# A change to a kernel

A Trainium2 kernel in Tile for eight cores. Each change is traced through the code before it is run; then its result is given, and at the end why.

## The inputs

From the reference program:

~~~python
D_MODEL = 2048
BATCH = 1
SEQ = 512
DEPTH = 1
GDN_HEADS = 8
GDN_DK = 128
GDN_DV = 128
GDN_CONV = 4
GDN_CHUNK = 64
GDN_QK = GDN_HEADS * GDN_DK
GDN_V = GDN_HEADS * GDN_DV
GDN_CONV_CH = 2 * GDN_QK + GDN_V
SWA_HEADS = 16
SWA_KV_HEADS = 4
SWA_HEAD_DIM = 64
SWA_WINDOW = 128
SWA_BLOCK = 128
SWA_Q = SWA_HEADS * SWA_HEAD_DIM
SWA_KV = SWA_KV_HEADS * SWA_HEAD_DIM
REL_BUCKETS = 32
REL_MAX_DIST = 128
EPS = 1e-6
IN_SPLITS = (GDN_QK, GDN_QK, GDN_V, GDN_V, GDN_HEADS, GDN_HEADS,
             SWA_Q, SWA_KV, SWA_KV, SWA_Q, D_MODEL, D_MODEL)
IN_COLS = sum(IN_SPLITS)
kernel_name = "hybrid_gdn_swa_gated_merge_block"
_first_inputs = setup_float32
_narrow_inputs = setup_float32
~~~

The reference program's inputs, by name, type and shape, before any split over the cores:

~~~text
x: bfloat16 [1, 512, 2048]
c: bfloat16 [1, 2048]
w_ada: bfloat16 [1, 2048, 6144]
b_ada: bfloat16 [1, 6144]
norm_gain: bfloat16 [1, 2048]
w_in: bfloat16 [1, 2048, 10768]
conv_w: bfloat16 [1, 4, 3072]
a_log: bfloat16 [1, 8]
dt_bias: bfloat16 [1, 8]
gdn_norm_gain: bfloat16 [1, 128]
q_norm_gain: bfloat16 [1, 64]
k_norm_gain: bfloat16 [1, 64]
sinks: bfloat16 [1, 16]
rel_bias: bfloat16 [32, 16]
w_branch_gdn: bfloat16 [1, 1024, 2048]
w_branch_swa: bfloat16 [1, 1024, 2048]
w_out: bfloat16 [1, 2048, 2048]
~~~

## The kernel

This version passes the check below.

~~~python
import math
import numpy as np
import ml_dtypes
import concourse.bass as bass
import concourse.tile as tile
from concourse import mybir
BF = mybir.dt.bfloat16
F32 = mybir.dt.float32
ACT = mybir.ActivationFunctionType
OP = mybir.AluOpType
AX = mybir.AxisListType
GROUPS = [list(range(8))]
NEG = -1e30
EPS = 1e-6
def input_shard_spec():
    return {}
def _bucket(d):
    if d < 16:
        return d
    return min(16 + int(math.log(d / 16.0) / math.log(8.0) * 16), 31)
def _consts():
    p = np.arange(128)
    parts, off, n = {}, {}, 0
    def add(name, a):
        nonlocal n
        parts[name] = a.astype(np.float32)
        off[name] = (n, n + a.shape[1])
        n += a.shape[1]
    add("id", np.eye(128))
    add("anti", np.eye(128)[::-1])
    add("tri", p[:, None] <= p[None, :])
    add("ones", np.ones((128, 128)))
    add("blk", (p[:, None] // 64 == p[None, :] // 64) / 64.0)
    add("mean", np.full((128, 128), 1 / 128.0))
    dup = np.zeros((128, 128))
    dup[np.arange(64), np.arange(64)] = 1
    dup[np.arange(64), 64 + np.arange(64)] = 1
    add("dup", dup)
    sc = np.zeros((128, 128))
    sc[0::32, :] = 1
    add("selq", sc)
    for k in range(7):
        s = 1 << k
        j, i = p[:, None], p[None, :]
        m = (j // (2 * s) == i // (2 * s)) & ((j & s) == 0) & ((i & s) != 0)
        add("lv%d" % k, m.astype(np.float32))
    oh = np.zeros((34, 384))
    for m in range(384):
        d = 255 - m
        if 0 <= d < 128:
            oh[_bucket(d), m] = 1
        else:
            oh[32:34, m] = NEG
    arr = np.concatenate([parts[k] for k in off], axis=1)
    return arr.astype(ml_dtypes.bfloat16), off, oh.astype(ml_dtypes.bfloat16)
def _sel():
    s = np.zeros((8, 128, 2), np.float32)
    for r in range(8):
        for j in range(4):
            s[r, 32 * j + r, 0] = 1
            s[r, 32 * j + 8 + r, 1] = 1
    return s
def kernel(tc, ins, outs):
    nc = tc.nc
    I = ins
    carr, coff, oarr = _consts()
    cdram = nc.inline_tensor(carr, name="constbf")
    sdram = nc.inline_tensor(_sel(), name="constsel")
    odram = nc.inline_tensor(oarr, name="constoh")
    pid = nc.partition_id()
    ds = bass.ds
    w_in = I["w_in"].rearrange("l (k p) c -> p (l k) c", p=128)
    wav = I["w_ada"].rearrange("l (k p) c -> p (l k) c", p=128)
    xv = I["x"].rearrange("b (t p) c -> p (b t) c", p=128)
    SYNC = mybir.DependencyInfo(mybir.DependencyClass.Sync, mybir.DependencyReason.DATA)
    LN2 = math.log(2.0)
    def after(a, b, why):
        tc.add_manual_dep(a.ins, b.ins.name, SYNC, reason=why)
    with (
        tc.sbuf_pool(name="sb", bufs=1) as sb,
        tc.sbuf_pool(name="wk", bufs=2) as wk,
        tc.psum_pool(name="pj", bufs=2) as pj,
        tc.psum_pool(name="gp", bufs=4) as gp,
        tc.psum_pool(name="sp", bufs=2) as sp,
        tc.tile_pool(name="dr", bufs=1, space=bass.MemoryType.DRAM) as dr,
        tc.manual_schedule(engines={mybir.EngineType.Activation, mybir.EngineType.SP, mybir.EngineType.PE, mybir.EngineType.DVE}),
    ):
        def S(name, shape, dt=BF, tag=None):
            return sb.tile(shape, dt, name=name, tag=tag or name)
        def W2(name, shape, dt=BF, tag=None, bufs=None):
            return wk.tile(shape, dt, name=name, tag=tag or name, bufs=bufs)
        clk = {"pe": 0.0, "act": 0.0, "dve": 0.0, "pool": 0.0}
        avail, freed, last, rings = {}, {}, {}, {}
        def nm_(ap):
            return ap.tensor.name
        def ready(x):
            if isinstance(x, (int, float)):
                return clk["pe"] + x
            return max(avail.get(nm_(x), 0.0), freed.get(nm_(x), 0.0))
        def run(eng, cost, outs_, ins_):
            t = max([clk[eng]] + [avail.get(nm_(a), 0.0) for a in ins_] + [freed.get(nm_(a), 0.0) for a in outs_])
            e = t + cost
            clk[eng] = e
            for a in outs_:
                avail[nm_(a)] = max(avail.get(nm_(a), 0.0), e + 0.15)
            for a in list(outs_) + list(ins_):
                last[nm_(a)] = max(last.get(nm_(a), 0.0), e + 0.15)
        def setav(ap, t):
            avail[nm_(ap)] = t
        def lane(n):
            x = 1
            for q in n.shape[1:]:
                x *= q
            return x
        def isap(x):
            return isinstance(x, bass.AP)
        class Eng:
            def __init__(self, e, key):
                self.e, self.key = e, key
            def preload_act_table_set(self, n):
                clk["act"] += 1.3
                return self.e.preload_act_table_set(n)
            def dma_start(self, **kw):
                return self.e.dma_start(**kw)
            def __getattr__(self, name):
                f = getattr(self.e, name)
                def call(*a, **kw):
                    o = [x for k, x in kw.items() if k in ("out", "accum_out") and isap(x)]
                    i = [x for k, x in kw.items() if k not in ("out", "accum_out") and isap(x)]
                    aps = [x for x in a if isap(x)]
                    if "out" not in kw:
                        o.append(aps[0])
                        aps = aps[1:]
                    i += aps
                    n = max(lane(x) for x in o + i) if name == "tensor_reduce" or "accum_out" in kw else lane(o[0])
                    if self.key == "act":
                        c = 0.1 + n * 0.00085 + (0.1 if "accum_out" in kw else 0)
                    elif self.key == "dve":
                        psum = any(nm_(x) in rings.get("psum", ()) for x in o + i)
                        f32 = any(x.dtype == F32 for x in o + i if lane(x) > 8)
                        c = 0.07 + n * (0.00105 if psum or f32 or name == "tensor_reduce" else 0.00055)
                    else:
                        c = 0.1 + n * 0.0021
                    run(self.key, c, o, i)
                    return f(*a, **kw)
                return call
        V, A, G, T = Eng(nc.vector, "dve"), Eng(nc.scalar, "act"), Eng(nc.gpsimd, "pool"), nc.tensor
        def ptile(pool, tag, bufs, name, shape, dt):
            t = pool.tile(list(shape), dt, name=name, tag=tag)
            ring = rings.setdefault(tag, [])
            if len(ring) >= bufs:
                freed[nm_(t[:])] = last.get(ring[-bufs], 0.0)
            ring.append(nm_(t[:]))
            rings.setdefault("psum", set()).add(nm_(t[:]))
            return t
        def PJ(name, shape=(128, 512), dt=F32):
            return ptile(pj, "pj", 2, name, shape, dt)
        def GP(name, shape=(128, 512), dt=F32):
            return ptile(gp, "gp", 4, name, shape, dt)
        def SP(name, shape=(128, 512), dt=F32):
            return ptile(sp, "sp", 2, name, shape, dt)
        def MM(out, lhsT, rhs, start=True, stop=True, **kw):
            run("pe", max(lane(rhs) * 0.000417 * (4 if rhs.dtype == F32 else 1), 0.065), [out], [lhsT, rhs])
            return T.matmul(out, lhsT=lhsT, rhs=rhs, start=start, stop=stop, **kw)
        def TR(out, in_, ident):
            run("pe", 0.07, [out], [in_])
            return T.transpose(out, in_, ident)
        cst = S("cst", [128, carr.shape[1]])
        def C(name):
            a, b = coff[name]
            return cst[:, a:b]
        rA = S("rA", [64, 128])
        rB = S("rB", [16, 128])
        scal = S("scal", [1, 4])
        wada = [S("wada%d" % i, [128, 8, 512], tag="B%d" % i) for i in range(2)]
        bgrow = S("bgrow", [1, 256])
        xp = S("xp", [64, 2048], tag="wbs")
        sel = S("sel", [128, 2], F32)
        relb = S("relb", [32, 2])
        oh = S("oh", [32, 384])
        mk = S("mk", [2, 384])
        epsc = S("epsc", [128, 1], F32)
        cactp = S("cactp", [128, 16, 32])
        wab = S("wab", [128, 16, 32])
        onef = S("onef", [128, 128], F32)
        D = nc.sync.dma_start
        A.preload_act_table_set("natural_log_exp_and_others")
        V.memset(epsc[:], EPS)
        V.memset(cactp[:], 0.0)
        V.memset(rB[:], 0.0)
        V.memset(wab[:], 0.0)
        V.memset(onef[:], 1.0)
        D(out=rA[0:16, :], in_=I["c"].rearrange("o (k p) -> (o k) p", p=128))
        A.dma_start(out=cst[:, 0:128], in_=cdram[:, 0:128])
        D(out=xp[:], in_=I["x"][0, ds(pid * 64, 64), :])
        A.dma_start(out=rA[16:32, :], in_=I["norm_gain"].rearrange("o (k p) -> (o k) p", p=128))
        A.dma_start(out=rA[32:64, :], in_=I["b_ada"][:, 0:4096].rearrange("o (k p) -> (o k) p", p=128))
        wpieces = (0, 4, 8, 12, 14, 16)
        for a, b in zip(wpieces, wpieces[1:]):
            D(out=wada[a // 8][:, a % 8:a % 8 + b - a, :], in_=wav[:, a:b, ds(pid * 512, 512)])
        A.dma_start(out=oh[:], in_=odram[0:32, :])
        A.dma_start(out=mk[:], in_=odram[32:34, :])
        A.dma_start(out=rB[12:13, :], in_=I["gdn_norm_gain"][:, :])
        A.dma_start(out=rB[13:14, 0:64], in_=I["q_norm_gain"][:, :])
        A.dma_start(out=rB[13:14, 64:128], in_=I["q_norm_gain"][:, :])
        A.dma_start(out=rB[14:15, 0:64], in_=I["k_norm_gain"][:, :])
        G.dma_start(out=relb[:], in_=I["rel_bias"][:, ds(pid * 2, 2)])
        for s in range(3):
            G.dma_start(out=rB[4 * s:4 * s + 4, :], in_=I["conv_w"][0, :, ds(pid * 128 + 1024 * s, 128)])
        G.dma_start(out=scal[:, 0:1], in_=I["a_log"][:, ds(pid, 1)])
        G.dma_start(out=scal[:, 1:2], in_=I["dt_bias"][:, ds(pid, 1)])
        G.dma_start(out=scal[:, 2:4], in_=I["sinks"][:, ds(pid * 2, 2)])
        idb = C("id")
        ps = SP("ps_rA", (128, 64), BF)
        TR(ps[:], rA[:], idb[0:64, 0:64])
        cA = S("cA", [128, 64], F32)
        V.tensor_copy(out=cA[:], in_=ps[:])
        ec = S("ec", [128, 16], F32)
        V.tensor_scalar(out=ec[:], in0=cA[:, 0:16], scalar1=-60.0, scalar2=None, op0=OP.max)
        A.activation(ec[:], ec[:], ACT.Exp, scale=-1.0)
        ssx = S("ssx", [64, 4], F32)
        jx = S("jx", [64, 2048], tag="wbg")
        A.activation(jx[:, 0:1088], xp[:, 0:1088], ACT.Square, accum_out=ssx[:, 0:1])
        V.tensor_scalar(out=ec[:], in0=ec[:], scalar1=1.0, scalar2=None, op0=OP.add)
        V.reciprocal(ec[:], ec[:])
        V.tensor_mul(out=cactp[:, :, 0], in0=cA[:, 0:16], in1=ec[:])
        V.scalar_tensor_tensor(out=jx[:, 1088:2048], in0=xp[:, 1088:2048], scalar=1.0, in1=xp[:, 1088:2048], op0=OP.mult, op1=OP.mult, accum_out=ssx[:, 1:2])
        V.tensor_add(out=ssx[:, 2:3], in0=ssx[:, 0:1], in1=ssx[:, 1:2])
        A.activation(ssx[:, 3:4], ssx[:, 2:3], ACT.Ln, scale=1.0 / 2048, bias=epsc[0:64, :])
        A.activation(ssx[:, 3:4], ssx[:, 3:4], ACT.Exp, scale=-0.5)
        V.tensor_scalar(out=xp[:, 0:1024], in0=xp[:, 0:1024], scalar1=ssx[:, 3:4], scalar2=None, op0=OP.mult)
        V.tensor_scalar(out=xp[:, 1024:2048], in0=xp[:, 1024:2048], scalar1=ssx[:, 3:4], scalar2=None, op0=OP.mult)
        pada = GP("ps_ada", (128, 128))
        def ada_mm(k0, k1):
            for k in range(k0, k1):
                for j in range(4):
                    MM(pada[32 * j:32 * j + 32, :], cactp[:, k, :], wada[k // 8][:, k % 8, 128 * j:128 * j + 128], start=k == 0, stop=k == 15, tile_position=(0, 32 * j))
        ada_mm(0, 4)
        xT = S("xT", [128, 16, 64])
        ps = [SP("ps_xT0", (128, 8, 64), BF), GP("ps_xT1", (128, 8, 64), BF)]
        for k in range(16):
            TR(ps[k // 8][:, k % 8, :], xp[:, k * 128:(k + 1) * 128], idb[0:64, 0:64])
        V.tensor_copy(out=xT[:, 0:8, :], in_=ps[0][:])
        A.copy(xT[:, 8:16, :], ps[1][:])
        ada_mm(4, 16)
        adar = S("adar", [128, 2, 128])
        V.tensor_copy(out=adar[:, 0, :], in_=pada[:])
        V.tensor_sub(out=adar[:, 1, :], in0=pada[:], in1=adar[:, 0, :])
        xg = [S("xg%d" % i, [128, 8, 256], tag="A%d" % i) for i in range(4)]
        adag = S("adag", [32, 256])
        with tc.collective(replica_groups=GROUPS, shared_outs=[t[:] for t in xg] + [adag[:]], sems=5, stream="x") as cc:
            def bx(i):
                return cc.remote_dma_broadcast_einops(xg[i][:], xT[:, 4 * i:4 * i + 4, :].rearrange("p k t -> p (k t)"), remote_sem=cc.sems[i], repeat="R p f -> S p R f")
            incs = [bx(0), bx(1)]
            inca = cc.remote_dma_broadcast_einops(adag[:], adar[0:128:32, :, :].rearrange("p h f -> p (h f)"), remote_sem=cc.sems[4], repeat="R p f -> S (R p) f")
            incs += [bx(2), bx(3)]
            trig = list(cc.triggers)
            cc.wait_inc(cc.sems[4], inca, acquire=[adag[:]])
            for i in range(4):
                cc.wait_inc(cc.sems[i], incs[i], acquire=[xg[i][:]])
        WT = {}
        def load_w(name, offs, pieces=1, gates=None):
            w = S("w_" + name, [128, 16, sum(n for _, n in offs)])
            kp = 16 // pieces
            for p_ in range(pieces):
                o = 0
                for off, n in offs:
                    d = D(out=w[:, p_ * kp:(p_ + 1) * kp, o:o + n], in_=w_in[:, p_ * kp:(p_ + 1) * kp, ds(off, n)])
                    if gates is not None:
                        after(d, gates[p_], "weights behind the first exchange")
                    o += n
            WT[name] = w
        NB = 128 * 8
        kvh = pid // 2
        load_w("kv", [(kvh * 64 + 5136, 64), (kvh * 64 + 5392, 64)], pieces=2, gates=[trig[1], trig[4]])
        load_w("qb", [(pid * 128 + 4112, 128)], pieces=2)
        D(out=cst[:, 128:NB], in_=cdram[:, 128:NB])
        load_w("k", [(pid * 128 + 1024, 128)])
        load_w("q", [(pid * 128, 128)])
        D(out=wab[:, :, 0:16], in_=w_in[:, :, 4096:4112])
        D(out=sel[:], in_=sdram[ds(pid, 1), :, :].rearrange("o p c -> p (o c)"))
        D(out=cst[:, NB:], in_=cdram[:, NB:])
        load_w("v", [(pid * 128 + 2048, 128)])
        load_w("zb", [(pid * 128 + 5648, 128)])
        load_w("za", [(pid * 128 + 3072, 128)])
        load_w("gb", [(pid * 256 + 8720, 256)])
        load_w("ga", [(pid * 256 + 6672, 256)])
        wbs = S("wbs", [128, 8, 256])
        D(out=wbs[:], in_=I["w_branch_swa"].rearrange("l (k p) c -> p (l k) c", p=128)[:, :, ds(pid * 256, 256)])
        wbg = S("wbg", [128, 8, 256])
        D(out=wbg[:], in_=I["w_branch_gdn"].rearrange("l (k p) c -> p (l k) c", p=128)[:, :, ds(pid * 256, 256)])
        wga = [S("wga%d" % i, [128, 8, 256], tag="w_" + "kq"[i]) for i in range(2)]
        for i in range(2):
            D(out=wga[i][:], in_=wav[:, 8 * i:8 * i + 8, ds(pid * 256 + 4096, 256)])
        D(out=bgrow[:], in_=I["b_ada"][:, ds(pid * 256 + 4096, 256)])
        wo = [S("wo%d" % i, [128, 8, 256], tag="w_" + ("kv", "qb")[i]) for i in range(2)]
        for i in range(2):
            D(out=wo[i][:], in_=I["w_out"].rearrange("l (k p) c -> p (l k) c", p=128)[:, 8 * i:8 * i + 8, ds(pid * 256, 256)])
        xo = S("xo", [128, 4, 256])
        D(out=xo[:], in_=xv[:, :, ds(pid * 256, 256)])
        pf = SP("pf", (2, 384))
        MM(pf[:], relb[:, :], oh[:])
        Fs = S("Fs", [2, 384])
        V.tensor_add(out=Fs[:], in0=pf[:], in1=mk[:])
        Fd = dr.tile([2, 384], BF, name="Fd")
        G.dma_start(out=Fd[:], in_=Fs[:])
        Br = S("Br", [128, 2, 256])
        fa = Fd[:]
        G.dma_start(out=Br[:], in_=bass.AP(fa.tensor, fa.offset, [[1, 128], [384, 2], [1, 256]]))
        ps = GP("ps_adac", (128, 32))
        MM(ps[:], adag[:, 0:128], idb[0:32, 0:32], start=True, stop=False)
        MM(ps[:], adag[:, 128:256], idb[0:32, 0:32], start=False, stop=True)
        adac = S("adac", [128, 32], F32)
        V.tensor_tensor(out=adac[:], in0=ps[:], in1=cA[:, 32:64], op=OP.add)
        ac = S("ac", [128, 16], F32)
        V.scalar_tensor_tensor(out=ac[:], in0=adac[:, 16:32], scalar=1.0, in1=cA[:, 16:32], op0=OP.add, op1=OP.mult)
        hTs = [S("hT%d" % i, [128, 8, 512], tag="C%d" % i) for i in range(2)]
        for k in range(16):
            src = xg[k // 4][:, :, (k % 4) * 64:(k % 4) * 64 + 64]
            dst = hTs[k // 8][:, k % 8, :].rearrange("p (r t) -> p r t", r=8)
            if k in (1, 4, 7, 10, 14):
                A.activation(dst, src, ACT.Identity, scale=ac[:, k:k + 1], bias=adac[:, k:k + 1])
            else:
                V.tensor_scalar(out=dst, in0=src, scalar1=ac[:, k:k + 1], scalar2=adac[:, k:k + 1], op0=OP.mult, op1=OP.add)
        ps = GP("ps_rB", (128, 16), BF)
        TR(ps[:], rB[:], idb[0:16, 0:16])
        cols = S("cols", [128, 16], F32)
        V.tensor_copy(out=cols[:], in_=ps[:])
        ps = SP("ps_scal", (128, 4))
        scalf = S("scalf", [1, 4], F32)
        V.tensor_copy(out=scalf[:], in_=scal[:])
        MM(ps[:], onef[0:1, :], scalf[:])
        scb = S("scb", [128, 4], F32)
        V.tensor_copy(out=scb[:], in_=ps[:])
        eal = S("eal", [128, 1], F32)
        A.activation(eal[:], scb[:, 0:1], ACT.Exp)
        gq = S("gq", [128, 1], F32)
        V.tensor_scalar(out=gq[:], in0=cols[:, 13:14], scalar1=0.125, scalar2=None, op0=OP.mult)
        gh = S("gh", [128, 1], F32)
        V.tensor_scalar(out=gh[:], in0=cols[:, 12:13], scalar1=0.5, scalar2=None, op0=OP.mult)
        idf = S("idf", [128, 128], F32)
        trif = S("trif", [128, 128], F32)
        selqf = S("selqf", [128, 128], F32)
        diag = S("diag", [128, 12, 128])
        for j in (4, 5, 6, 7, 0, 1, 2, 3):
            V.tensor_scalar(out=diag[:, j, :], in0=idb, scalar1=cols[:, j:j + 1], scalar2=None, op0=OP.mult)
        V.tensor_copy(out=idf[:], in_=idb)
        for j in (8, 9, 10, 11):
            G.tensor_scalar(out=diag[:, j, :], in0=idb, scalar1=cols[:, j:j + 1], scalar2=None, op0=OP.mult)
        G.tensor_copy(out=trif[:], in_=C("tri"))
        G.tensor_copy(out=selqf[:], in_=C("selq"))
        done = set()
        def proj(ps, name, c0=0, t0=0, t1=512):
            w = WT[name]
            setav(w[:], arrive.get(name, 0.0))
            yield [ps[:], w[:]]
            for k in range(16):
                MM(ps[:], w[:, k, c0:c0 + 128], hTs[k // 8][:, k % 8, t0:t1], start=k == 0, stop=k == 15)
                yield []
        R = {}
        th = [S("th%d" % i, [128, 2, 512], F32, tag="A%d" % i) for i in range(2)]
        zs = [S("zs%d" % i, [128, 512]) for i in range(2)]
        oo = [S("oo%d" % i, [128, 512]) for i in range(2)]
        def filler():
            for name in ("kv", "qb"):
                ps = PJ("pj_" + name)
                yield from proj(ps, name)
                R[name] = S("raw_" + name, [128, 512])
                A.copy(R[name][:], ps[:])
                done.add(name)
            for name in "kq":
                yield from rawproj(name)
            pab = PJ("pab")
            for kk in range(4):
                for j in range(4):
                    k = 4 * kk + j
                    MM(pab[32 * j:32 * j + 32, :], wab[:, k, :], hTs[k // 8][:, k % 8, :], start=kk == 0, stop=kk == 3, tile_position=(0, 32 * j))
            abp = S("abp", [128, 512], F32)
            A.copy(abp[:], pab[:])
            R["ab"] = abp
            done.add("abd")
            yield from rawproj("v")
            yield from zgate(1, "zb")
            done.add("zb")
            yield from zgate(0, "za")
            done.add("za")
            yield from ggate(1, "gb", 0, 512)
            yield from ggate(0, "ga", 0, 256)
            done.add("ga0")
            yield from gate_row()
            yield from wait("y0")
            yield from ggate(0, "ga", 256, 512)
            done.add("ga1")
        def rawproj(name):
            ps = PJ("pj_" + name)
            yield from proj(ps, name)
            raw = S("raw_" + name, [128, 515])
            V.memset(raw[:, 0:3], 0.0)
            (A.copy if name == "v" else V.tensor_copy)(raw[:, 3:515], ps[:])
            R[name] = raw
            done.add(name)
        def zgate(i, name):
            ps = PJ("pj_" + name)
            yield from proj(ps, name)
            e = W2("e_" + name, [128, 512], F32, "e_z", bufs=1)
            A.activation(e[:], ps[:], ACT.Tanh, scale=0.5)
            V.scalar_tensor_tensor(out=zs[i][:], in0=e[:], scalar=1.0, in1=ps[:], op0=OP.add, op1=OP.mult)
        def ggate(i, name, t0, t1):
            for m in range(2):
                ps = PJ("pj_" + name, (128, t1 - t0))
                yield from proj(ps, name, 128 * m, t0, t1)
                A.activation(th[i][:, m, t0:t1], ps[:], ACT.Tanh, scale=0.5)
        gbc = S("gbc", [128, 256], F32)
        def gate_row():
            ps = PJ("ps_gate", (128, 256))
            for kk in range(4):
                for j in range(4):
                    k = 4 * kk + j
                    MM(ps[32 * j:32 * j + 32, :], cactp[:, k, :], wga[k // 8][:, k % 8, :], start=kk == 0, stop=kk == 3, tile_position=(0, 32 * j))
                    yield []
            gr = S("gr", [128, 256], F32)
            V.tensor_scalar(out=gr[:], in0=ps[:], scalar1=0.5, scalar2=None, op0=OP.mult)
            bgf = S("bgf", [1, 256], F32)
            V.tensor_scalar(out=bgf[:], in0=bgrow[:], scalar1=0.5, scalar2=None, op0=OP.mult)
            ps = PJ("ps_gbc", (128, 256))
            yield [gr[:]]
            MM(ps[:], selqf[:], gr[:], start=True, stop=False)
            MM(ps[:], onef[0:1, :], bgf[:], start=False, stop=True)
            V.tensor_copy(out=gbc[:], in_=ps[:])
        mx = S("mx", [128, 2, 4], F32)
        sm_ = S("smx", [128, 2, 4], F32)
        es = S("es", [128, 2, 4], F32)
        nm = S("nm", [128, 2, 4], F32)
        pr = S("pr", [128, 2, 4, 256], tag="pr")
        PT = S("PT", [128, 2, 4, 256], tag="PT")
        og = [S("og%d" % i, [128, 8, 512], tag="B%d" % i) for i in range(2)]
        def wait(key):
            while key not in done:
                yield 0.2
        def swa():
            def qknorm(ps, rows_n, gcol, name):
                sq = S("sq_" + name, [rows_n, 512])
                A.activation(sq[:], ps[0:rows_n, :], ACT.Square)
                pm_ = SP("pms_" + name, (rows_n, 512))
                yield [sq[:], pm_[:]]
                MM(pm_[:], C("blk")[0:rows_n, 0:rows_n], sq[:])
                l = W2("l_" + name, [rows_n, 512], F32, "lnt")
                A.activation(l[:], pm_[:], ACT.Ln, bias=epsc[0:rows_n, :])
                A.activation(l[:], l[:], ACT.Exp, scale=-0.5)
                o = S("n_" + name, [rows_n, 512])
                V.scalar_tensor_tensor(out=o[:], in0=ps[0:rows_n, :], scalar=gcol, in1=l[:], op0=OP.mult, op1=OP.mult)
                R["n" + name] = o
            yield from wait("kv")
            kvb = R["kv"]
            yield from qknorm(R["kv"], 64, cols[0:64, 14:15], "k")
            yield [kvb[:]]
            pv = SP("pv", (128, 4, 128), BF)
            for n in range(4):
                TR(pv[:, n, :], kvb[:, n * 128:(n + 1) * 128], idb)
            vtok = S("vtok", [128, 4, 64])
            A.mul(vtok[:], pv[:, :, 64:128], 0.5)
            pd = SP("pdup")
            yield [R["nk"][:], pd[:]]
            MM(pd[:], C("dup")[0:64, :], R["nk"][:])
            kd2 = S("kd2", [128, 512])
            V.tensor_copy(out=kd2[:], in_=pd[:])
            yield from wait("qb")
            yield from qknorm(R["qb"], 128, gq[:], "q")
            qn = R["nq"]
            done.add("swanorm")
            yield from wait("texp")
            yield [qn[:], kd2[:]]
            def piece(b2, h):
                pl = SP("pl%d%d" % (b2, h), (128, 2, 256))
                yield [pl[:]]
                for i in range(2):
                    n = 2 * b2 + i
                    lo_ = 0 if n else 128
                    k0 = (n - 1) * 128 + lo_
                    MM(pl[:, i, lo_:256], C("anti"), Br[:, h, lo_:256], start=True, stop=False)
                    MM(pl[:, i, lo_:256], qn[64 * h:64 * h + 64, n * 128:(n + 1) * 128], kd2[64 * h:64 * h + 64, k0:(n + 1) * 128], start=False, stop=True)
                if b2 == 0:
                    V.tensor_reduce(out=mx[:, h, 0:1], in_=pl[:, 0, 128:256], axis=AX.X, op=OP.max)
                    V.tensor_reduce(out=mx[:, h, 1:2], in_=pl[:, 1, :], axis=AX.X, op=OP.max)
                else:
                    V.tensor_reduce(out=mx[:, h, 2:4], in_=pl[:], axis=AX.X, op=OP.max)
                c2 = slice(2 * b2, 2 * b2 + 2)
                V.tensor_scalar(out=nm[:, h, c2], in0=mx[:, h, c2], scalar1=scb[:, 2 + h:3 + h], scalar2=-1.0, op0=OP.max, op1=OP.mult)
                V.tensor_scalar(out=es[:, h, c2], in0=nm[:, h, c2], scalar1=scb[:, 2 + h:3 + h], scalar2=None, op0=OP.add)
                for i in range(2):
                    n = 2 * b2 + i
                    lo_ = 0 if n else 128
                    A.activation(pr[:, h, n, lo_:256], pl[:, i, lo_:256], ACT.Exp, bias=nm[:, h, n:n + 1], accum_out=sm_[:, h, n:n + 1])
                A.activation(es[:, h, c2], es[:, h, c2], ACT.Exp)
            def norm(b2):
                c2 = slice(2 * b2, 2 * b2 + 2)
                V.tensor_add(out=es[:, :, c2], in0=es[:, :, c2], in1=sm_[:, :, c2])
                V.reciprocal(es[:, :, c2], es[:, :, c2])
                for h in range(2):
                    for n in (2 * b2, 2 * b2 + 1):
                        lo_ = 0 if n else 128
                        V.tensor_scalar(out=pr[:, h, n, lo_:256], in0=pr[:, h, n, lo_:256], scalar1=es[:, h, n:n + 1], scalar2=None, op0=OP.mult)
            for b2 in range(2):
                yield from piece(b2, 0)
                yield from piece(b2, 1)
                norm(b2)
            yield [pr[:]]
            ob = S("ob", [128, 512])
            pob = SP("pob")
            for n in range(4):
                b0 = 0 if n else 1
                ptp = SP("ptp", (128, 2, 256), BF)
                yield [ptp[:]]
                for h in range(2):
                    for b in range(b0, 2):
                        TR(ptp[:, h, b * 128:(b + 1) * 128], pr[:, h, n, b * 128:(b + 1) * 128], idb)
                A.copy(PT[:, :, n, b0 * 128:256], ptp[:, :, b0 * 128:256])
                yield [PT[:]]
                for h in range(2):
                    for b in range(b0, 2):
                        MM(pob[64 * h:64 * h + 64, n * 128:(n + 1) * 128], vtok[:, n - 1 + b, :], PT[:, h, n, b * 128:(b + 1) * 128], start=b == b0, stop=b == 1, tile_position=(0, 64 * h))
            V.tensor_copy(out=ob[:], in_=pob[:])
            done.add("pv")
            yield from wait("zb")
            G.tensor_mul(out=oo[1][:], in0=ob[:], in1=zs[1][:])
            done.add("oo1")
        def conv_silu(name, s):
            raw = R[name]
            pc = GP("pc_" + name)
            for tap in range(4):
                MM(pc[:], diag[:, 4 * s + tap, :], raw[:, tap:tap + 512], start=tap == 0, stop=tap == 3)
            e = W2("e_" + name, [128, 512], F32, "e_silu")
            A.activation(e[:], pc[:], ACT.Tanh, scale=0.5)
            o = S("cv_" + name, [128, 512])
            V.scalar_tensor_tensor(out=o[:], in0=e[:], scalar=1.0, in1=pc[:], op0=OP.add, op1=OP.mult)
            R["c" + name] = o
        def gdn():
            yield from wait("k")
            yield from wait("swanorm")
            A.preload_act_table_set("exp_and_others")
            yield [R["k"][:]]
            conv_silu("k", 1)
            kT = R["ck"]
            sqk = S("sqk", [128, 2, 512])
            V.tensor_mul(out=sqk[:, 0, :], in0=kT[:], in1=kT[:])
            yield from wait("q")
            yield [R["q"][:]]
            conv_silu("q", 0)
            qT = R["cq"]
            V.tensor_mul(out=sqk[:, 1, :], in0=qT[:], in1=qT[:])
            A.preload_act_table_set("natural_log_exp_and_others")
            yield from wait("abd")
            done.add("gstart")
            abp = R["ab"]
            yield [abp[:]]
            ps = GP("ps_ab", (128, 4, 2))
            for n in range(4):
                MM(ps[:, n, :], abp[:, n * 128:(n + 1) * 128], sel[:])
            U8 = S("U8", [128, 8], F32)
            V.tensor_scalar(out=U8[:, 0:4], in0=ps[:, :, 1], scalar1=scb[:, 1:2], scalar2=None, op0=OP.add)
            V.tensor_scalar(out=U8[:, 4:8], in0=ps[:, :, 0], scalar1=-1.0, scalar2=None, op0=OP.mult)
            ab8 = S("ab8", [128, 8], F32)
            V.scalar_tensor_tensor(out=ab8[:], in0=U8[:], scalar=-1.0, in1=U8[:], op0=OP.mult, op1=OP.min)
            A.activation(ab8[:], ab8[:], ACT.Exp)
            A.activation(ab8[:], ab8[:], ACT.Ln, bias=1.0)
            sp8 = S("sp8", [128, 8], F32)
            V.scalar_tensor_tensor(out=sp8[:], in0=U8[:], scalar=0.0, in1=ab8[:], op0=OP.max, op1=OP.add)
            g4 = S("g4", [128, 4], F32)
            V.tensor_scalar(out=g4[:], in0=sp8[:, 0:4], scalar1=eal[:], scalar2=-1.0, op0=OP.mult, op1=OP.mult)
            yield [g4[:]]
            pg = GP("pg", (128, 8))
            MM(pg[:, 0:4], trif[:], g4[:])
            MM(pg[:, 4:8], onef[:], g4[:])
            gc = S("gc", [128, 8], F32)
            V.tensor_copy(out=gc[:], in_=pg[:])
            yield [sqk[:]]
            pn = GP("pn", (128, 8))
            for s in range(2):
                for n in range(4):
                    MM(pn[:, 4 * s + n:4 * s + n + 1], sqk[:, s, n * 128:(n + 1) * 128], C("ones")[:, 0:1])
            lnr = S("lnr", [128, 8], F32)
            A.activation(lnr[:], pn[:], ACT.Ln, scale=0.25, bias=epsc[:])
            V.tensor_scalar(out=lnr[:], in0=lnr[:], scalar1=-0.5, scalar2=-LN2, op0=OP.mult, op1=OP.add)
            ex = S("ex", [128, 24], F32)
            M, P, Q, KD, GL, LB = (ex[:, 4 * i:4 * i + 4] for i in range(6))
            V.tensor_sub(out=M, in0=lnr[:, 0:4], in1=gc[:, 0:4])
            V.tensor_add(out=P, in0=lnr[:, 0:4], in1=gc[:, 0:4])
            V.tensor_sub(out=P, in0=P, in1=sp8[:, 4:8])
            V.scalar_tensor_tensor(out=Q, in0=lnr[:, 4:8], scalar=-0.5 * math.log(128.0), in1=gc[:, 0:4], op0=OP.add, op1=OP.add)
            exx = S("exx", [128, 20], F32)
            eP, eKD, eGL, eB = exx[:, 0:4], exx[:, 8:12], exx[:, 12:16], exx[:, 16:20]
            AT = S("AT", [128, 4, 128])
            qd = S("qd", [128, 512])
            CT = [[None] * 7, [None] * 7]
            Um, Tm, LT = [None, None], [None, None], [None, None]
            def halfmask(name):
                return C(name).unsqueeze(1).to_broadcast([128, 2, 128])
            pks = []
            for x in range(2):
                pk_ = GP("pkk%d" % x, (128, 2, 128))
                for i in range(2):
                    c = slice((2 * x + i) * 128, (2 * x + i + 1) * 128)
                    MM(pk_[:, i, :], kT[:, c], kT[:, c])
                pks.append(pk_)
            yield [ex[:]]
            prs = [GP("prP%d" % x, (128, 2, 128)) for x in range(2)]
            for n in range(4):
                MM(prs[n // 2][:, n % 2, :], P[:, n:n + 1].to_broadcast([128, 128]), idf[:])
            for x in range(2):
                d = W2("dP%d" % x, [128, 2, 128], F32, "dP")
                e = W2("eL%d" % x, [128, 2, 128], F32, "eL")
                for i in range(2):
                    n = 2 * x + i
                    V.tensor_scalar(out=d[:, i, :], in0=prs[x][:, i, :], scalar1=M[:, n:n + 1], scalar2=20.0, op0=OP.add, op1=OP.min)
                A.activation(e[:], d[:], ACT.Exp)
                L = S("LT%d" % x, [128, 2, 128])
                V.tensor_mul(out=L[:], in0=pks[x][:], in1=e[:])
                for k in range(7):
                    CT[x][k] = S("CT%d%d" % (k, x), [128, 2, 128])
                V.tensor_mul(out=CT[x][0][:], in0=L[:], in1=halfmask("lv0"))
                u = W2("U%d_0" % x, [128, 2, 128], BF, "U%d" % x)
                V.tensor_sub(out=u[:], in0=halfmask("id"), in1=CT[x][0][:])
                Um[x] = u
                LT[x] = L
            for x in range(2):
                V.tensor_mul(out=CT[x][1][:], in0=LT[x][:], in1=halfmask("lv1"))
            for k in range(2, 7):
                for x in range(2):
                    (V if k == 2 else G).tensor_mul(out=CT[x][k][:], in0=LT[x][:], in1=halfmask("lv%d" % k))
            V.tensor_add(out=KD, in0=M, in1=gc[:, 4:8])
            V.tensor_copy(out=GL, in_=gc[:, 4:8])
            V.tensor_scalar(out=LB, in0=sp8[:, 4:8], scalar1=-1.0, scalar2=-LN2, op0=OP.mult, op1=OP.add)
            A.activation(exx[:], ex[:, 4:24], ACT.Exp)
            A.preload_act_table_set("exp_and_others")
            done.add("texp")
            yield [Um[0][:]]
            for x in range(2):
                pt = GP("pT%d" % x, (128, 2, 128), BF)
                for i in range(2):
                    TR(pt[:, i, :], Um[x][:, i, :], idb)
                t = W2("T%d_0" % x, [128, 2, 128], BF, "T%d" % x)
                A.copy(t[:], pt[:])
                Tm[x] = t
            yield [Tm[0][:], CT[0][1][:]]
            def level(k):
                W = [None, None]
                for x in range(2):
                    pw = GP("pw%d%d" % (k, x), (128, 2, 128))
                    for i in range(2):
                        MM(pw[:, i, :], CT[x][k][:, i, :], Tm[x][:, i, :])
                    w = W2("W%d%d" % (k, x), [128, 2, 128], BF, "W%d" % x)
                    A.copy(w[:], pw[:])
                    W[x] = w
                yield [W[0][:], Um[0][:]]
                pus = [None, None]
                for x in range(2):
                    pu = pus[x] = GP("pu%d%d" % (k, x), (128, 2, 2, 128))
                    for i in range(2):
                        if k < 6:
                            MM(pu[:, 1, i, :], Um[x][:, i, :], W[x][:, i, :])
                    for i in range(2):
                        MM(pu[:, 0, i, :], W[x][:, i, :], Um[x][:, i, :])
                if k < 6:
                    for x in range(2):
                        t = W2("T%d_%d" % (x, k), [128, 2, 128], BF, "T%d" % x)
                        V.tensor_sub(out=t[:], in0=Tm[x][:], in1=pus[x][:, 1])
                        Tm[x] = t
                for x in range(2):
                    u = W2("U%d_%d" % (x, k), [128, 2, 128], BF, "U%d" % x)
                    V.tensor_sub(out=u[:], in0=Um[x][:], in1=pus[x][:, 0])
                    Um[x] = u
                yield [Tm[0][:]] + ([CT[0][k + 1][:]] if k < 6 else [Um[0][:]])
            def decayA():
                prQ = GP("prQ", (128, 4, 128))
                dQ = W2("dQ", [128, 4, 128], F32, "dQ", bufs=1)
                eA = W2("eA", [128, 4, 128], BF, "eA", bufs=1)
                eQ = W2("eQ", [128, 4, 128], BF, "eQ", bufs=1)
                for n in range(4):
                    MM(prQ[:, n, :], Q[:, n:n + 1].to_broadcast([128, 128]), idf[:])
                for n in range(4):
                    V.tensor_scalar(out=dQ[:, n, :], in0=prQ[:, n, :], scalar1=M[:, n:n + 1], scalar2=20.0, op0=OP.add, op1=OP.min)
                A.activation(eQ[:], prQ[:], ACT.Exp)
                A.activation(eA[:], dQ[:], ACT.Exp)
                G.tensor_mul(out=qd[:], in0=qT[:], in1=eQ[:].rearrange("p n t -> p (n t)"))
                G.affine_select(out=eA[:], in_=eA[:], pattern=[[0, 4], [1, 128]], compare_op=OP.is_ge, fill=0.0, base=0, channel_multiplier=-1)
                pkq = GP("pkq", (128, 4, 128))
                yield [pkq[:]]
                for n in range(4):
                    c = slice(n * 128, (n + 1) * 128)
                    MM(pkq[:, n, :], kT[:, c], qT[:, c])
                V.tensor_mul(out=AT[:], in0=pkq[:], in1=eA[:])
            vk = S("vk", [128, 4, 256])
            kd = S("kd", [128, 4, 128])
            def bc(col):
                return col.unsqueeze(2).to_broadcast([128, 4, 128])
            yield from level(1)
            pkt = GP("pkt", (128, 4, 128), BF)
            for n in range(4):
                TR(pkt[:, n, :], kT[:, n * 128:(n + 1) * 128], idb)
            V.tensor_mul(out=vk[:, :, 128:256], in0=pkt[:], in1=bc(eP))
            for n in range(4):
                A.mul(kd[:, n, :], pkt[:, n, :], eKD[:, n:n + 1])
            yield from level(2)
            yield from decayA()
            yield from level(3)
            yield from wait("v")
            yield [R["v"][:]]
            conv_silu("v", 2)
            yield from level(4)
            yield [R["cv"][:]]
            pvt = GP("pvt", (128, 4, 128), BF)
            for n in range(4):
                TR(pvt[:, n, :], R["cv"][:, n * 128:(n + 1) * 128], idb)
            V.tensor_mul(out=vk[:, :, 0:128], in0=pvt[:], in1=bc(eB))
            yield from level(5)
            yield from level(6)
            yield [vk[:], Um[0][:], Um[1][:]]
            uw = S("uw", [128, 4, 256], tag="diag")
            for x in range(2):
                p = GP("puw%d" % x, (128, 2, 256))
                for i in range(2):
                    MM(p[:, i, :], Um[x][:, i, :], vk[:, 2 * x + i, :])
                (A.copy if x else V.tensor_copy)(uw[:, 2 * x:2 * x + 2, :], p[:])
            yield [uw[:]]
            pm = GP("pm", (128, 2, 128))
            for n in (1, 2):
                MM(pm[:, n - 1, :], uw[:, n, 128:256], kd[:, n, :])
            nM = S("nM", [128, 2, 128])
            A.mul(nM[:], pm[:], -1.0)
            pS = [GP("pS0", (128, 128))]
            MM(pS[0][:], kd[:, 0, :], uw[:, 0, 0:128])
            St = [S("St%d" % n, [128, 128]) for n in range(3)]
            V.tensor_copy(out=St[0][:], in_=pS[0][:])
            pq = GP("pq")
            for n in range(4):
                MM(pq[:, n * 128:(n + 1) * 128], uw[:, n, 128:256], AT[:, n, :])
            Qp = S("Qp", [128, 512])
            V.tensor_sub(out=Qp[:], in0=qd[:], in1=pq[:])
            yield [nM[:], St[0][:]]
            for n in range(1, 3):
                p = GP("pS%d" % n, (128, 128))
                MM(p[:], kd[:, n, :], uw[:, n, 0:128], start=True, stop=False)
                MM(p[:], nM[:, n - 1, :], St[n - 1][:], start=False, stop=True)
                V.scalar_tensor_tensor(out=St[n][:], in0=St[n - 1][:], scalar=eGL[:, n:n + 1], in1=p[:], op0=OP.mult, op1=OP.add)
                yield [St[n][:]]
            po = GP("po")
            for n in range(4):
                c = slice(n * 128, (n + 1) * 128)
                if n > 0:
                    MM(po[:, c], St[n - 1][:], Qp[:, c], start=True, stop=False)
                MM(po[:, c], uw[:, n, 0:128], AT[:, n, :], start=n == 0, stop=True)
            so = S("so", [128, 512])
            A.activation(so[:], po[:], ACT.Square)
            A.preload_act_table_set("natural_log_exp_and_others")
            yield [so[:]]
            pms = GP("pms")
            MM(pms[:], C("mean"), so[:])
            lo = W2("lo", [128, 512], F32, "lnt")
            A.activation(lo[:], pms[:], ACT.Ln, bias=epsc[:])
            A.activation(lo[:], lo[:], ACT.Exp, scale=-0.5)
            A.preload_act_table_set("exp_and_others")
            on = W2("on", [128, 512], F32, "e_silu")
            V.scalar_tensor_tensor(out=on[:], in0=po[:], scalar=gh[:], in1=lo[:], op0=OP.mult, op1=OP.mult)
            yield from wait("za")
            V.tensor_mul(out=oo[0][:], in0=on[:], in1=zs[0][:])
            done.add("oo0")
        PIECES = ((0, 256), (256, 384), (384, 512))
        acc = [S("acc%d" % m, [128, 512], F32) for m in range(2)]
        mix = [S("mix%d" % i, [128, 2, b - a]) for i, (a, b) in enumerate(PIECES)]
        fo = [S("fo%d" % n, [128, 256]) for n in range(4)]
        FG = []
        def bcast(cc, i, dst, src):
            n = cc.remote_dma_broadcast_einops(dst[:], src, remote_sem=cc.sems[i], repeat="R p f -> S p R f")
            cc.wait_inc(cc.sems[i], n, acquire=[dst[:]])
        def exchange(stream, dst, src):
            with tc.collective(replica_groups=GROUPS, shared_outs=[dst[:]], sems=1, stream=stream) as cc:
                bcast(cc, 0, dst, src)
        def tail():
            yield from wait("oo1")
            exchange("o1", og[1], oo[1][:])
            setav(og[1][:], avail[nm_(oo[1][:])] + 6.5)
            yield [og[1][:]]
            for m in range(2):
                ps = SP("y1%d" % m)
                yield [ps[:]]
                for k in range(8):
                    MM(ps[:], wbs[:, k, 128 * m:128 * m + 128], og[1][:, k, :], start=k == 0, stop=k == 7)
                    yield []
                V.scalar_tensor_tensor(out=acc[m][:], in0=th[1][:, m, :], scalar=1.0, in1=ps[:], op0=OP.add, op1=OP.mult)
            yield from wait("oo0")
            exchange("o0", og[0], oo[0][:])
            setav(og[0][:], avail[nm_(oo[0][:])] + 6.5)
            yield [og[0][:]]
            mg = [S("mg%d" % i, [128, 8, 2 * (b - a)], tag=t) for i, ((a, b), t) in enumerate(zip(PIECES, ("w_gb", "w_v", "w_zb")))]
            fg = [S("fg%d" % n, [128, 8, 256], tag=t) for n, t in enumerate(("A2", "A3", "w_za", "pr"))]
            FG.extend(fg)
            for i, (a, b) in enumerate(PIECES):
                yield from wait("ga0" if i == 0 else "ga1")
                for m in range(2):
                    ps = GP("y0%d%d" % (i, m), (128, b - a))
                    yield [ps[:]]
                    for k in range(8):
                        MM(ps[:], wbg[:, k, 128 * m:128 * m + 128], og[0][:, k, a:b], start=k == 0, stop=k == 7)
                    tt = W2("ty%d%d" % (i, m), [128, b - a], F32, "ty")
                    V.scalar_tensor_tensor(out=tt[:], in0=th[0][:, m, a:b], scalar=1.0, in1=ps[:], op0=OP.add, op1=OP.mult)
                    V.tensor_add(out=mix[i][:, m, :], in0=tt[:], in1=acc[m][:, a:b])
                exchange("m%d" % i, mg[i], mix[i][:].rearrange("p m t -> p (m t)"))
                setav(mg[i][:], avail[nm_(mix[i][:])] + 5.5)
                done.add("y%d" % i)
            for n in range(4):
                i = max(n - 1, 0)
                w_ = PIECES[i][1] - PIECES[i][0]
                t0 = n * 128 - PIECES[i][0]
                ps = (PJ if n % 2 == 0 else GP)("o%d" % n, (128, 256))
                yield [mg[i][:]]
                for k in range(16):
                    c0 = (k % 2) * w_ + t0
                    MM(ps[:], mg[i][:, k // 2, c0:c0 + 128], wo[k // 8][:, k % 8, :], start=k == 0, stop=k == 15)
                t = W2("tf", [128, 256], F32, "tf")
                V.tensor_mul(out=t[:], in0=ps[:], in1=gbc[:])
                V.tensor_add(out=fo[n][:], in0=t[:], in1=xo[:, n, :])
                exchange("f%d" % n, fg[n], fo[n][:])
        for e_ in clk:
            clk[e_] = 24.5
        for k in (avail, freed, last):
            k.clear()
        arrive = dict(qb=32.0, k=35.0, q=38.0, v=43.5, zb=46.5, za=49.5, gb=53.0, ga=56.0)
        streams = [[gdn(), 0.0], [swa(), 0.0], [tail(), 0.0], [filler(), 0.0]]
        while streams:
            now = clk["pe"] + 0.1
            ok = [s_ for s_ in streams if s_[1] <= now]
            s_ = ok[0] if ok else min(streams, key=lambda q: q[1])
            clk["pe"] = max(clk["pe"], s_[1])
            try:
                w_ = next(s_[0])
                s_[1] = max(map(ready, w_), default=0.0) if isinstance(w_, list) else clk["pe"] + w_
            except StopIteration:
                streams.remove(s_)
        ov = outs[0].rearrange("b (n p) (r c) -> p r (b n) c", p=128, r=8)
        for n in range(4):
            D(out=ov[:, :, n, :], in_=FG[n][:])
~~~

## The check

Each version is built for the chip and then run in the instruction-level simulator with its race detector on. The run must end, and the outputs must be finite and agree with the reference within bounds. A version can fail by a data race, a semaphore race, a deadlock, NaN or inf, wrong values, a read of memory that it has not written, or a refusal by the build. The simulator fills memory that was never written with NaN and refuses most reads of bytes that still belong to an earlier tile. Tile gives a tile its slot at its first write; tiles of one tag take their slots in the order in which the code first writes them, while other ready work may be reordered; a deadlock over slots is found when the kernel is built. The race detector takes semaphore waits and drains, with what follows from them, as order. Queue order serves between TensorE's matmuls and transposes, except in the row-tile case below; on another engine it does not order a compute instruction's write after an earlier compute instruction's read, whatever the distance. It also counts as data races, when nothing orders them, two engines on one PSUM bank and 32-partition quadrant, reads included; two matmuls from different row tiles of one tiling mode into one bank and quadrant; and two Pool instructions in which different Q7 cores both read or both write the same 16 partitions, the cores being counted from each operand's start partition. A wait on an engine's compute instruction covers its earlier compute instructions. Most reads of SBUF or PSUM bytes last written under another tensor's name are refused, padding included.

## Change 1, to the kernel above

~~~diff
--- before.py
+++ after.py
@@ -183,18 +183,22 @@
         cactp = S("cactp", [128, 16, 32])
         wab = S("wab", [128, 16, 32])
         onef = S("onef", [128, 128], F32)
+        mhalf = S("mhalf", [128, 4], F32)
         D = nc.sync.dma_start
         A.preload_act_table_set("natural_log_exp_and_others")
         V.memset(epsc[:], EPS)
+        V.memset(mhalf[:], -0.5)
         V.memset(cactp[:], 0.0)
         V.memset(rB[:], 0.0)
         V.memset(wab[:], 0.0)
         V.memset(onef[:], 1.0)
         D(out=rA[0:16, :], in_=I["c"].rearrange("o (k p) -> (o k) p", p=128))
+        NB = 128 * 8
         A.dma_start(out=cst[:, 0:128], in_=cdram[:, 0:128])
         D(out=xp[:], in_=I["x"][0, ds(pid * 64, 64), :])
         A.dma_start(out=rA[16:32, :], in_=I["norm_gain"].rearrange("o (k p) -> (o k) p", p=128))
         A.dma_start(out=rA[32:64, :], in_=I["b_ada"][:, 0:4096].rearrange("o (k p) -> (o k) p", p=128))
+        A.dma_start(out=cst[:, 128:NB], in_=cdram[:, 128:NB])
         wpieces = (0, 4, 8, 12, 14, 16)
         for a, b in zip(wpieces, wpieces[1:]):
             D(out=wada[a // 8][:, a % 8:a % 8 + b - a, :], in_=wav[:, a:b, ds(pid * 512, 512)])
@@ -270,11 +274,9 @@
                         after(d, gates[p_], "weights behind the first exchange")
                     o += n
             WT[name] = w
-        NB = 128 * 8
         kvh = pid // 2
         load_w("kv", [(kvh * 64 + 5136, 64), (kvh * 64 + 5392, 64)], pieces=2, gates=[trig[1], trig[4]])
         load_w("qb", [(pid * 128 + 4112, 128)], pieces=2)
-        D(out=cst[:, 128:NB], in_=cdram[:, 128:NB])
         load_w("k", [(pid * 128 + 1024, 128)])
         load_w("q", [(pid * 128, 128)])
         D(out=wab[:, :, 0:16], in_=w_in[:, :, 4096:4112])
@@ -468,7 +470,6 @@
             yield from qknorm(R["qb"], 128, gq[:], "q")
             qn = R["nq"]
             done.add("swanorm")
-            yield from wait("texp")
             yield [qn[:], kd2[:]]
             def piece(b2, h):
                 pl = SP("pl%d%d" % (b2, h), (128, 2, 256))
@@ -751,16 +752,23 @@
                 MM(po[:, c], uw[:, n, 0:128], AT[:, n, :], start=n == 0, stop=True)
             so = S("so", [128, 512])
             A.activation(so[:], po[:], ACT.Square)
-            A.preload_act_table_set("natural_log_exp_and_others")
             yield [so[:]]
-            pms = GP("pms")
-            MM(pms[:], C("mean"), so[:])
-            lo = W2("lo", [128, 512], F32, "lnt")
-            A.activation(lo[:], pms[:], ACT.Ln, bias=epsc[:])
-            A.activation(lo[:], lo[:], ACT.Exp, scale=-0.5)
-            A.preload_act_table_set("exp_and_others")
+            pms = GP("pms", (128, 4))
+            for n in range(4):
+                MM(pms[:, n:n + 1], so[:, n * 128:(n + 1) * 128], C("mean")[:, 0:1])
+            ms = S("ms", [128, 4], F32)
+            V.tensor_scalar(out=ms[:], in0=pms[:], scalar1=EPS, scalar2=None, op0=OP.add)
+            rs = S("rs", [128, 4], F32)
+            G.tensor_tensor(out=rs[:], in0=ms[:], in1=mhalf[:], op=OP.pow)
+            setav(rs[:], avail[nm_(ms[:])] + 1.0)
+            yield [rs[:]]
+            lo = GP("lo")
+            for n in range(4):
+                MM(lo[:, n * 128:(n + 1) * 128], rs[:, n:n + 1].to_broadcast([128, 128]), idf[:])
+            los = S("los", [128, 512], F32, tag="sqk")
+            A.copy(los[:], lo[:])
             on = W2("on", [128, 512], F32, "e_silu")
-            V.scalar_tensor_tensor(out=on[:], in0=po[:], scalar=gh[:], in1=lo[:], op0=OP.mult, op1=OP.mult)
+            V.scalar_tensor_tensor(out=on[:], in0=po[:], scalar=gh[:], in1=los[:], op0=OP.mult, op1=OP.mult)
             yield from wait("za")
             V.tensor_mul(out=oo[0][:], in0=on[:], in1=zs[0][:])
             done.add("oo0")
~~~

### Trace

1. Hunks in order.
- Setup: new SBUF tile `mhalf` [128,4] F32 with a DVE memset to -0.5. `NB` is defined earlier. The load of `cst[:, 128:NB]` now goes out on the Activation queue, before the `wada` pieces.
- Weights: the old `NB` line and the SP-queue load of `cst[:, 128:NB]` are removed.
- `swa`: `yield from wait("texp")` is removed before the logits pieces.
- End of `gdn`: the Ln/Exp rsqrt over a [128,512] bank and two table preloads go. In come `pms` (128,4), `ms`, `rs`, a Pool `pow`, a PSUM tile `lo`, and `los` under tag `sqk`. The final multiply reads `los`.

2. `cst` load. `_consts` adds id, anti, tri, ones, blk, mean, dup and selq, 8 blocks of 128 columns, before the lv masks. So `NB` = 1024 and the columns 0:128, 128:1024 and 1024:1920 remain covered once each. Could the early transposes collide with the later write? They read `idb`, columns 0:128, disjoint from 128:1024. Readers of anti, blk, dup and the rest are emitted after the load and go through tile `cst`, so Tile inserts the wait. The load needs nothing computed, so on the Activation queue it waits for no compute. The gates on the kv pieces are tied to `trig[1]` and `trig[4]` and do not mention the moved DMA. Closed.

3. Removed wait on "texp". What did it order? Either data that the pieces need, or activation tables.
- Data: `piece` reads `Br`, `qn`, `kd2`, `scb` and `C("anti")`. `Br` comes from the Pool DMA chain `Fs` -> `Fd` -> `Br`, `scb` from `ps_scal`, both emitted before the streams start. `qn` and `kd2` are emitted earlier inside `swa`. None comes from `gdn`.
- Tables: pieces use Exp, then a Copy. `gdn` switches to `exp_and_others` after "swanorm", then to `natural_log_exp_and_others`, then back just before "texp". Exp is in both sets by the Trainium skill's ScalarE page, and copy is in every set. `swa`'s own Ln calls precede `done.add("swanorm")`, which `gdn` still awaits before its first switch. Closed.

4. Slots of the `sp` ring (2 banks) with `swa` running earlier. First trip: `pl00` and `pl01` take the two slots. `pl10` needs `pl00` released, whose readers (two `tensor_reduce`, two Exp) are emitted within the same piece. `pl11` needs `pl01` likewise. Then `ptp` at n=0 is written first and `pob` takes the other slot. `ptp` at n=1 needs only the previous `ptp`, read by `A.copy(PT...)`, emitted at once. At n=3 the same holds; then `ob` reads `pob`. `gdn` uses no SP tile, and `tail` takes `y10` only after "oo1". In every interleaving each releasing reader is emitted before the next writer, so no cycle arises on the four engines in emission order. The stream loop also ends: "texp" is still added, with nobody waiting on it, and "zb", "oo1" and "oo0" are still produced. Closed.

5. Earlier `oo1`. The exchange "o1" may now be emitted earlier. Its destination `og[1]` has tag `B1`, last held by `wada1`, read by `ada_mm(4, 16)` before the streams. `pr` is written before `fg[3]` of the same tag, which `tail` meets only after "oo0". The same program runs on every core, so the collectives keep one order. Closed.

6. The new sum of squares. `so` is [dv, token] bf16. `MM(pms[:, n:n+1], so[:, n*128:(n+1)*128], C("mean")[:, 0:1])` has K=128, M=128, N=1 and gives pms[t,n] = sum over dv of so/128. For n=0, 1, 3 the columns are 0, 1, 3 and the tokens 0:128, 128:256, 384:512. All four have start=True in one bank. The PSUM page says that `first_mm` clears bits, not data; each column gets one matmul and nothing accumulates, so earlier columns stay. DVE reads all four columns after the last. Closed.

7. `rs`. `ms` = pms + EPS on DVE, PSUM to SBUF F32. The Pool instruction reads `ms` and `mhalf`, both SBUF, and writes `rs` in SBUF, so the rule against PSUM on Pool is met. All three are [128,4] F32. `mhalf` is written whole by its memset under its own name. Value: (mean+EPS)^-0.5, what exp(-0.5*ln(mean+EPS)) gave. The base is at least 1e-6, so no NaN.
Is `OP.pow` legal in a Pool `tensor_tensor`? The Trainium skill does not say which ALU operators Pool takes there, so this stays a residual risk. The `Eng` wrapper handles keyword operands: `out` is the output, `in0` and `in1` inputs, `op` not an AP. `avail[nm_(ms[:])]` was set by `run`.

8. Broadcast. `MM(lo[:, chunk], rs[:, n:n+1].to_broadcast([128,128]), idf[:])` gives lo[m,t] = sum over k of rs[k,n]*I[k,t] = rs[t,n], right for every partition m. Both operands are F32, and `idf` was written in full before the streams. The four chunks fill 512 F32, one bank, again with single-matmul groups. Closed.

9. GP ring, 4 banks. The order near the end is pq, pS1, pS2, po, pms, lo. `po` stays live until `on`; `pms` takes the slot of `pq`, read by `Qp`, and `lo` that of `pS1`, read by `St[1]`. Both reads are emitted earlier. `tail` takes GP only after "oo0". While `lo` is written or copied, `po` is in another bank, so no bank is shared between engines. Closed.

10. `los` under tag `sqk`: `sqk` is 2*512*2 = 2048 bytes, `los` 512*4 = 2048. With bufs=1 the slot must be free: the last readers of `sqk` are the `pn` matmuls, long before. `A.copy(los[:], lo[:])` writes all 512 columns. The last multiply then has one PSUM tensor, `po`, and one SBUF tensor, `los`; the PSUM page allows at most one PSUM tensor input on VectorE. Closed.

11. Removed preloads. After "texp" the set is `exp_and_others`. The remaining activations are Square, Copy, `A.mul`, Tanh and Exp; no Ln follows, since `lnr` and `ab8` come before "texp". The dropped pair left that same set active, so the later Tanh calls see no change. `l_k` and `l_q` keep the `lnt` tag.

12. Space, with each tile rounded to 32 bytes per partition. The `sb` pool before the change: up to `ssx` 29920; `wbg`, `xT`, `adar`, A0-A3 and `adag` to 53472; weights to 98528; `xo` through the C tiles to 118944; `cols` through `diag` to 123776; to `abp` 135136; to `PT` 146528; to `cv` 156256; to LT 168928; to `so` 175328; `acc`, `mix` and `fo` to 183520. The `wk` pool: e_z 2048, lnt 4096, e_silu 4096, dP 2048, eL 2048, U/T/W 6144, dQ 2048, eA and eQ 2048, ty 2048, tf 2048 = 28672. Total 212192 against 212992 (208 KiB, which the skill gives as approximate). Growth: `mhalf`, `ms`, `rs`, 96 bytes, giving 212288. It fits, with 704 bytes left by that approximate limit.

13. Weighing. No fault was found. The riskiest new access is the Pool `pow` on `ms` and `mhalf`: its memories, shapes and writers close, while the operator's support rests on the builder. The SBUF sum is tight, closed by 704 bytes against the approximate 208 KiB. The reordered `swa` closes by `swanorm` and the SP ring. The forecast is that the version passes, with a build refusal as the main alternative.

Verdict before the run: it passes the check (chance of passing: 86 in 100).

### Result

The version read memory that it had not written, or went out of bounds.

~~~text
concourse.bass_interp.WorkerFailure: Worker process crashed during simulation: 2 (exit code 1), 4 (exit code 1), 7 (exit code 1), 8 (exit code 1)
Worker 2 raised RuntimeError: Attempt to read data for sbuf tensor th1_403 (id: 67) accessed memory that's potentially conflicting with
- xg1_277 (line 89, id: 30)
(The other workers' errors are in this exception's `raised`, and on stderr.)
~~~

## Trying a fix

Worker 2 reports a read of `th1_403` in bytes still held by `xg1_277`; both tiles use tag `A1`. `th[1]` is written only by the Tanh calls of `ggate(1, "gb", 0, 512)` in `filler`, and read in `tail` by the `acc[m]` multiplies. `tail` waits only for "oo1", which needs `ob` and "zb"; "zb" is added before the gb projection starts. Removing `wait("texp")` lets "oo1" come early. `tail` precedes `filler` in `streams`, so its reads can be emitted before the writes. Step 5 followed only `og[1]` and `pr`. A repair must put both gb halves before the reads, here by an explicit key. Waiting after the o1 exchange keeps that exchange and the logits early. The reads of `th[0]`, `zs` and `gbc` are already covered by ga0, ga1, za and zb.

~~~diff
--- before.py
+++ after.py
@@ -388,4 +388,5 @@
             done.add("za")
             yield from ggate(1, "gb", 0, 512)
+            done.add("gb")
             yield from ggate(0, "ga", 0, 256)
             done.add("ga0")
@@ -788,4 +789,5 @@
             exchange("o1", og[1], oo[1][:])
             setav(og[1][:], avail[nm_(oo[1][:])] + 6.5)
+            yield from wait("gb")
             yield [og[1][:]]
             for m in range(2):
~~~

The key "gb" is added after both Tanh writes, so every read of `th[1]` is emitted behind them. `filler` waits for nothing from `tail` before that point; its first such wait is "y0", so the new wait ends. No tile, byte or bank is added, and `y10` is taken after the wait. The remaining risk is a fault hidden behind the crash, chiefly the Pool `pow` or its values; the other reordered readers have their keys. Chance of passing: 88 in 100.

The patched version passed the check.

The run confirms that the key cures the fault and that the Pool `pow` and its values pass; the patched version was not run on a chip. Waiting before the `y1` matmuls orders slightly more than the read of `th[1]` needs: they can no longer be emitted ahead of the gate-b projection. The wait could stand inside the loop, just before the `acc[m]` multiply, while an SP bank is held. The change is kept whole.

## Why change 1 failed

The rule comes from the code and the message: Tile orders by emission, so a read emitted before its write cannot wait for it. A key in `done` is what fixes that emission order. Before the change, the "texp" wait together with the modelled times kept these reads behind their writes, without any declared order.

A chip would be harmed: without the write first, `acc` is computed from leftover exchange data, then sent on in `mix`.

The trace in hindsight. Step 5 stopped at the destination `og[1]`, the tag of `pr` and the order of collectives. It assumed that the other inputs of the stage after "oo1" were already emitted. Step 4's "The stream loop also ends" is true, but its list of "zb", "oo1" and "oo0" could have shown that gate b has no key: `filler` adds "ga0" and "ga1" after `ggate` of "ga", and nothing after `ggate(1, "gb", 0, 512)`. Listing each read of `tail` against its `wait` keys would have shown it. In the kernel before the change, the modelled `arrive` times and the 6.5 delay also took part in holding `tail` back; that was timing.

Step 3 asked only about the data of `piece` and the activation tables, not about what the removed wait gave to the consumers of "oo1". Step 13 was therefore wrong that the reordered `swa` closes by `swanorm` and the SP ring, and wrong to name the Pool `pow` as the riskiest access: the patched version keeps it and passes. Step 8 covers `idf` rightly. Step 12's closing sum was not what decided, and its 704 bytes rest on an approximate limit.

To carry over. When a wait between Python generators that emit instructions is removed, list every tile read later by the released generator and by the generators that wait for its keys. For each, find what puts its write earlier in emission: the order of the code itself or a `done` key. Modelled arrival times do not guarantee that order.
